# A change to a kernel

A Trainium2 kernel in raw Bass. Each change is traced through the code before it is run; then its result is given, and at the end why.

## The inputs

From the reference program:

~~~python
D_MODEL = 1024
BATCH = 1
SEQ = 256
DEPTH = 2
N_MIXERS = 2
N_SSM_LAYERS = (DEPTH + 1) // 2
N_ATTN_LAYERS = DEPTH // 2
RMS_EPS = 1e-6
SSM_GROUP = 16
SSM_GROUPS = D_MODEL // SSM_GROUP
SSM_STATE = 64
STEP_MIN = 1e-3
STEP_MAX = 1e-1
ATTN_HEAD_DIM = 64
ATTN_HEADS = D_MODEL // ATTN_HEAD_DIM
DILATED_GROUPS = ((128, 1), (512, 4), (2048, 16))
N_DIL_GROUPS = len(DILATED_GROUPS)
QKV_COLS = N_DIL_GROUPS * 3 * ATTN_HEADS * ATTN_HEAD_DIM
ATTN_BLOCK = 128
ROPE_THETA = 10000.0
PEER_HEADS = 8
PEER_N_KEYS = 128
PEER_N_EXPERTS = PEER_N_KEYS * PEER_N_KEYS
PEER_KEY_DIM = 256
PEER_HALF = PEER_KEY_DIM // 2
PEER_TOPK = 16
PEER_CHUNK = 128
kernel_name = "hybrid_s5_dilated_attn_peer"
_drawn_inputs = setup_inputs
def setup_inputs(seed: int = 0) -> dict:
    key = jax.random.key(seed)
    ks = jax.random.split(key, 20)
    f32 = jnp.float32
    nrm = jax.random.normal
    nA, nB = N_SSM_LAYERS, N_ATTN_LAYERS
    G, P, H = SSM_GROUPS, SSM_STATE, SSM_GROUP
    x = nrm(ks[0], (BATCH, SEQ, D_MODEL), f32)
    norm_mix = 1.0 + 0.02 * nrm(ks[1], (DEPTH, D_MODEL), f32)
    norm_ffn = 1.0 + 0.02 * nrm(ks[2], (DEPTH, D_MODEL), f32)
    norm_final = 1.0 + 0.02 * nrm(ks[3], (D_MODEL,), f32)
    s5_lam_re = -0.5 + 0.01 * nrm(ks[4], (nA, G, P), f32)
    s5_lam_im = jnp.pi * jnp.arange(P, dtype=f32) + 0.01 * nrm(ks[5], (nA, G, P), f32)
    s5_log_step = jax.random.uniform(ks[6], (nA, G), f32,
                                     minval=math.log(STEP_MIN), maxval=math.log(STEP_MAX))
    s5_b_re = nrm(ks[7], (nA, G, P, H), f32) * (2 * H) ** -0.5
    s5_b_im = nrm(ks[8], (nA, G, P, H), f32) * (2 * H) ** -0.5
    s5_c_re = nrm(ks[9], (nA, G, H, P), f32) * (2 * P) ** -0.5
    s5_c_im = nrm(ks[10], (nA, G, H, P), f32) * (2 * P) ** -0.5
    s5_d = nrm(ks[11], (nA, D_MODEL), f32)
    s5_w_glu = nrm(ks[12], (nA, D_MODEL, 2 * D_MODEL), f32) * D_MODEL ** -0.5
    attn_w_qkv = nrm(ks[13], (nB, D_MODEL, QKV_COLS), f32) * D_MODEL ** -0.5
    attn_w_o = nrm(ks[14], (nB, ATTN_HEADS * ATTN_HEAD_DIM, D_MODEL), f32) * (
        ATTN_HEADS * ATTN_HEAD_DIM) ** -0.5
    peer_w_q = nrm(ks[15], (DEPTH, D_MODEL, PEER_HEADS * PEER_KEY_DIM), f32) * D_MODEL ** -0.5
    peer_sub_keys = nrm(ks[16], (DEPTH, PEER_HEADS, 2, PEER_N_KEYS, PEER_HALF), f32) * PEER_HALF ** -0.5
    peer_u = nrm(ks[17], (DEPTH, PEER_N_EXPERTS, D_MODEL), f32) * D_MODEL ** -0.5
    peer_v = nrm(ks[18], (DEPTH, PEER_N_EXPERTS, D_MODEL), f32) * PEER_HEADS ** -0.5
    return {"x": x, "norm_mix": norm_mix, "norm_ffn": norm_ffn, "norm_final": norm_final,
            "s5_lam_re": s5_lam_re, "s5_lam_im": s5_lam_im, "s5_log_step": s5_log_step,
            "s5_b_re": s5_b_re, "s5_b_im": s5_b_im, "s5_c_re": s5_c_re, "s5_c_im": s5_c_im,
            "s5_d": s5_d, "s5_w_glu": s5_w_glu, "attn_w_qkv": attn_w_qkv, "attn_w_o": attn_w_o,
            "peer_w_q": peer_w_q, "peer_sub_keys": peer_sub_keys, "peer_u": peer_u,
            "peer_v": peer_v}
def setup_inputs(seed=0):
    import zlib
    import numpy as np
    out = dict(_drawn_inputs(seed))
    spreads = {}
    factors = {}
    for name, (base, spread) in spreads.items():
        noise = np.random.default_rng([zlib.crc32(name.encode()), seed]).standard_normal(out[name].shape)
        drawn = base * np.exp(spread * noise) if base else spread * noise
        out[name] = __import__('jax').numpy.asarray(drawn.astype(out[name].dtype))
    for name, factor in factors.items():
        out[name] = (out[name] * factor).astype(out[name].dtype)
    return out
~~~

## The kernel

This version passes the check below. Parts that the changes do not touch are left out, as marked.

~~~python
from collections import namedtuple
from contextlib import ExitStack
import numpy as np
import concourse.bass as bass
from concourse import mybir
F32 = mybir.dt.float32
U32 = mybir.dt.uint32
ALU = mybir.AluOpType
ACT = mybir.ActivationFunctionType
AX = mybir.AxisListType
P = 128
D = 1024
# ... lines 13 to 16 left out
GROUPS, STATE, GH = 64, 64, 16
PAIRS = GROUPS // 2
PPT = PAIRS // KT
HEADS, DH = 16, 64
DILATED = ((128, 1), (512, 4), (2048, 16))
NG = len(DILATED)
# ... lines 23 to 35 left out
NH = HEADS // 2
# ... lines 37 to 45 left out
M_AT = (0, NG * P)
M_ALL = NG * P + NG * 2 * P
# ... lines 48 to 55 left out
def build(nc, x, gains, lam, b_in, c_out, d_skip, w_glu, w_qkv, w_o, w_q, keys, experts, consts,
          masks, out):
    ctx = ExitStack()
    with ctx:
        def sb(name, shape, dt=F32):
            return ctx.enter_context(nc.sbuf_tensor(name, shape, dt))
        def sem(name):
            return ctx.enter_context(nc.semaphore(name))
# ... lines 64 to 76 left out
        rows = lay[:, :, 0].bitcast(U32)
        dots = sb("dots", [P, 2, 2])
        gelus = sb("gelus", [P, 2, 2])
        S = sb("S", [P, 2, 2, TG])
# ... lines 81 to 85 left out
        mx = sb("mx", [P, NC * HEADS])
        nmx = sb("nmx", [P, NC * HEADS])
        den = sb("den", [P, NC * HEADS])
        rden = sb("rden", [P, NC * HEADS])
        skip = sb("skip", [P, KT])
        ps = ctx.enter_context(nc.psum_tensor("ps", [P, 8, 512], F32))
# ... lines 92 to 96 left out
        def banks(a, b):
            return ps[:, a:b, :].rearrange("p b n -> p (b n)")
# ... lines 99 to 125 left out
        (lre, lim, step, xr, turn, whole, frac, sn, cs, lbre, lbim, dn, rdn, ta, tb, cre, cim,
# ... lines 127 to 147 left out
        K0 = view(area, 0, NG, 8, P)
        V0 = view(area, 3072, NG, D)
        K1 = view(area, 6144, NG, 4, P)
        V1 = view(area, 7680, NG, BLOCK)
        QT = view(area, 9216, NG, 4, P)
# ... lines 153 to 155 left out
        SS = [view(area, 10752 + 768 * i, 768) for i in range(2)]
        PT = [view(area, 12288 + 768 * i, 768) for i in range(2)]
        mask = view(area, 13824, 2 * NG * P)
# ... lines 159 to 185 left out
        var_ready = sem("var_ready")
        root_ready = sem("root_ready")
        normed = sem("normed")
        turned = sem("turned")
        hT_ready = sem("hT_ready")
        lam_dve = sem("lam_dve")
        lam_act = sem("lam_act")
        tab_dve = sem("tab_dve")
        x_ready = sem("x_ready")
        whole_ready = sem("whole_ready")
        tab_pool = sem("tab_pool")
        mg_ready = sem("mg_ready")
        tab_act = sem("tab_act")
        coef_ready = sem("coef_ready")
        c_ready = sem("c_ready")
        pool_step = sem("pool_step")
        zr_ready = sem("zr_ready")
        zi_ready = sem("zi_ready")
        z0_ready = sem("z0_ready")
        pool_prod = sem("pool_prod")
        ms_ready = sem("ms_ready")
        scanned = sem("scanned")
        cw_ready = sem("cw_ready")
        bu_ready = sem("bu_ready")
        bu_used = sem("bu_used")
        prod_ready = sem("prod_ready")
        y_ready = sem("y_ready")
        y_open = sem("y_open")
        y_base = sem("y_base")
        y_gelu = sem("y_gelu")
        sig_ready = sem("sig_ready")
        glu_done = sem("glu_done")
        q_copied = sem("q_copied")
        first_q = sem("first_q")
        score_done = sem("score_done")
        score_copied = sem("score_copied")
        best_ready = sem("best_ready")
        gate_exp = sem("gate_exp")
        sel_ready = sem("sel_ready")
        idx_ready = sem("idx_ready")
        first_rows = sem("first_rows")
        h_spread = sem("h_spread")
        hrep_ready = sem("hrep_ready")
        landed = [sem(f"landed{i}") for i in range(RING)]
        dots_ready = sem("dots_ready")
        gelu_ready = sem("gelu_ready")
        gated = sem("gated")
        s_ready = sem("s_ready")
        v_pe = sem("v_pe")
        peer_done = sem("peer_done")
        acc_roped = sem("acc_roped")
        acc_v = sem("acc_v")
        roped = sem("roped")
# ... lines 239 to 244 stand in the diff
        p_turned = sem("p_turned")
        pT_copied = sem("pT_copied")
        pv_done = sem("pv_done")
        o_scaled = sem("o_scaled")
        o_turned = sem("o_turned")
        oT_ready = sem("oT_ready")
        wo_done = sem("wo_done")
        out_ready = sem("out_ready")
        out_done = sem("out_done")
        block = ctx.enter_context(nc.Block())
        class Gather:
            def __init__(self, slot):
                self.slot, self.done = slot, 0
            def at(self, phase, n):
                if phase is None:
                    return
                end = STEPS * phase + 2 * min(n, PAIRS_G)
# ... lines 262 to 267 stand in the diff
            last_phase = ph == 2 * NC - 1 and (i > 0 or heads[1] > 1)
            return QUARTERS * ph + i + 2 + last_phase
        FIRST = [(0, 0, (h, h + 1)) for h in range(QH)]
        LAST = [(2 * NC - 1, 0, (h, h + 1)) for h in range(QH)]
        BANKS0 = (5, 6, 7, 4)
        PARTS0_AT = (4, 5, 6, 7, 9, 13, 17, 21, 25, 27, 30, 34)
        S5_AT = 10, 14, 19, 23, 28, 32, 37, 41, 46
        ON_POOL = {5: 1, 6: 1}
        ACT_TURNS = 3
        SPREAD_TO = (2, 3, 2, 3, 2, 3, 4, 2)
        SPREAD_BEHIND = (None, None, 0, 1, 2, 3, None, 4)
        TOPK_PARTS = 4
        GLU_AT, NORM1_AT, WQ_AT = 46, 51, 54
        QKV_AT = 3, 27
        PARTS_AT = (1, 3, 4, 5, 7, 8, 9, 10, 11, 13, 14, 15)
# ... lines 283 to 288 stand in the diff
        LAST_PARTS = (None, None, None, None, 5, 7, 9, 11, 14, 17, 20, 23, 25, 28, 31, 34)
        LAST_NORM = 40
        @block.sync
        def _(sp):
            def load_gain(n):
                which = n % 2
                sp.dma_start(gains_at[which][:, :],
                             gains[n:n + 1, :].to_broadcast([P, D])).then_inc(gain_in[which], 16)
            def load_keys(layer):
                sp.dma_start(keysT[:, :, :], keys[layer]).then_inc(keys_in, 16)
            sp.dma_start(small[:, 0:3, :], lam).then_inc(lam_in, 16)
            sp.dma_start(con[:, 0:C_IOTA], consts[:, 0:C_IOTA]).then_inc(ramp_in, 16)
            sp.dma_start(X[:, 0, :], x[0:P, :]).then_inc(x_in[0], 16)
            load_gain(0)
            sp.dma_start(WB.rearrange("p a b c -> p (a b c)"), b_in).then_inc(wb_in, 16)
            sp.dma_start(craw[:, :, :, :], c_out).then_inc(craw_in, 16)
            sp.dma_start(con[:, C_IOTA:C_ALL], consts[:, C_IOTA:C_ALL]).then_inc(con_in, 16)
            sp.dma_start(skip[:, :], d_skip).then_inc(skip_in, 16)
            sp.dma_start(X[:, 1, :], x[P:2 * P, :]).then_inc(x_in[1], 16)
            def weights(layer, c, first, last):
                for i in range(first, last):
                    n = item(layer, c, i)
                    if layer == 0:
                        src = w_glu[i] if i < WQ0 else w_q[0, i - WQ0]
                    elif i < WO:
                        src = w_qkv[i]
                    elif i < WQ1:
                        src = w_o[i - WO]
                    else:
                        src = w_q[1, i - WQ1]
                    if n == 1:
                        sp.wait_ge(glu_used, 2)
                    if n >= 2:
                        sp.wait_ge(w_used, n - 1)
                    sp.dma_start(wt[:, n % 2].rearrange("p k n -> p (k n)"), src).then_inc(w_in[n % 2], 16)
            def next_gain(e, n):
                sp.wait_ge(normed, e + 1)
                load_gain(n)
            for i in range(4):
                sp.dma_start(wglu[i].rearrange("p k n -> p (k n)"), w_glu[i]).then_inc(glu_in[i], 16)
            weights(0, 0, 4, 5)
            load_gain(1)
            load_keys(0)
            weights(0, 0, 5, 6)
            sp.wait_ge(glu_used, 4)
            for i in range(2):
                sp.dma_start(wq_ring[i].rearrange("p k n -> p (k n)"), w_q[0, 2 + i]).then_inc(wq_in[i], 16)
            weights(0, 1, 0, 1)
            next_gain(norm_event(0, 1, 0), 2)
            sp.wait_ge(idx_ready, event(0, QUARTERS - 1))
            weights(0, 1, 1, 8)
            next_gain(norm_event(0, 1, 1), 3)
            for c in range(NC):
                weights(1, c, 0, 8)
# ... lines 343 to 345 left out
                n = NG * P * (c + 1)
                sp.dma_start(mask[:, 0:n], masks[:, M_AT[c]:M_AT[c] + n]).then_inc(mask_in, 16)
# ... lines 348 to 354 left out
        def _(pe):
            def slot(s):
                u, second = divmod(s, 2)
                if not second:
                    return
                phase, at = divmod(s, STEPS)
                n, j = divmod(at, QUAD)
# ... lines 362 to 364 left out
                for half in range(2):
                    for i in range(2):
                        t = j - 1 + i
                        last = pe.matmul(ps[TG * t:TG * (t + 1), half, :], S[:, u % 2, i, :],
                                         ring[:, (2 * u + i) % RING, D + half * 512:D + (half + 1) * 512],
                                         start=(n == 0), stop=(n == QUADS - 1), skip_group_check=True)
                last.then_inc(v_pe, 1)
            g = Gather(slot)
            def spread_block(phase, u, bank, behind):
                j, half = divmod(u, 2)
                rows_j = slice(TG * j, TG * (j + 1))
                if behind is not None:
                    pe.wait_ge(hrep_ready, 2 * QUAD * phase + behind + 1)
                pe.matmul(ps[:, bank, :], rep[rows_j, :], H[rows_j, half * 512:(half + 1) * 512],
                          start=True, stop=True, skip_group_check=True).then_inc(h_spread, 1)
# ... lines 380 to 419 left out
            def project_turned(n, bank, second_half=None, parts=(0, 1, 2, 3), done=None, w=None,
# ... lines 421 to 424 left out
                for k in range(KT):
                    if k == KT // 2 and second_half is not None:
                        pe.wait_ge(hT_ready, second_half + 1)
                    for m in parts:
                        last = pe.matmul(ps[:, bank, m * P:(m + 1) * P], w[:, k, m * P:(m + 1) * P],
                                         hT[:, k, :], start=(opens and k == 0 and m == parts[0]),
                                         stop=(k == KT - 1), skip_group_check=True)
# ... lines 432 to 465 left out
            def score_quarter(ph, i, heads=(0, QH)):
                pe.wait_ge(q_copied, event(ph, i, heads))
                bank = 4 + i + (heads == (1, 2))
                for m in range(2 * heads[0], 2 * heads[1]):
                    last = pe.matmul(ps[:, bank, m * P:(m + 1) * P], qT[:, i % 2, m, :],
                                     keysT[:, QHP * i + m, :], start=True, stop=True,
                                     skip_group_check=True)
# ... lines 473 to 484 left out
            def s5_bu(c, k):
# ... lines 486 to 490 left out
                for r in range(2):
                    for q in range(PPT):
                        quad = slice(32 * q, 32 * (q + 1))
                        last = pe.matmul(ps[:, 4 + q, r * P:(r + 1) * P], WB[quad, k, r, :],
                                         hT[quad, k, :], start=True, stop=True, skip_group_check=True)
# ... lines 496 to 498 left out
            def s5_y(c, k):
# ... lines 500 to 507 left out
                for i, (w, m) in enumerate(((0, p1), (0, p3), (1, p2), (1, p4))):
                    for q in range(PPT):
                        last = pe.matmul(ps[32 * q:32 * (q + 1), 2, 0:P],
                                         CW[:, PPT * k + q, w, :], m[:, q, :],
                                         start=False, stop=(i == 3),
                                         skip_group_check=True)
                last.then_inc(y_ready, 1)
            def glu_first(k):
                pe.wait_ge(y_gelu, k + 1)
                for i in (2, 0, 3, 1):
                    if k == 0:
                        pe.wait_ge(glu_in[i], 16)
                    if i == 1:
                        if k + 1 < KT:
                            pe.wait_ge(y_base, k + 2)
                        last = pe.matmul(ps[:, 2, P:512], gT[:, k, :], wglu[1][:, k, 0:384], start=False,
                                         stop=(k == KT - 1), skip_group_check=True)
                        if k == KT - 1:
                            last = glu_rest(k)
                    else:
                        bank = (3, None, 0, 1)[i]
                        last = pe.matmul(ps[:, bank, :], gT[:, k, :], wglu[i][:, k, :], start=(k == 0),
                                         stop=(k == KT - 1), skip_group_check=True)
                    if k == KT - 1:
                        last.then_inc(glu_used, 1)
            def glu_rest(k):
                return pe.matmul(ps[:, 4, 0:P], gT[:, k, :], wglu[1][:, k, 384:512], start=(k == 0),
                                 stop=(k == KT - 1), skip_group_check=True)
            def first_scores():
# ... lines 537 to 539 left out
                def score(count, bank, i, parts=(0, 1, 2, 3)):
                    pe.wait_ge(q_copied, count)
                    for m in parts:
                        last = pe.matmul(ps[:, bank, m * P:(m + 1) * P], qT[:, i % 2, m, :],
                                         keysT[:, QHP * i + m, :], start=True, stop=True,
                                         skip_group_check=True)
# ... lines 546 to 555 left out
                    pe.wait_ge(wq_in[i - 2], 16)
                    project_turned(None, BANKS0[i], done=wq_used, w=wq_ring[i - 2])
                g.at(0, 1)
                score(3, BANKS0[2], 2)
                score(4, BANKS0[3], 3)
                g.at(0, 2)
                project_turned(item(0, 0, WQ0 + 1), BANKS0[1])
                g.at(0, 3)
                score(5, BANKS0[1], 1)
            def layer0(gphase, c):
                e = norm_event(0, c, 0)
                if c == 0:
                    turn_halves(H, e, 0)
                    pe.wait_ge(half_copied, 1)
                    pe.wait_ge(wb_in, 16)
                else:
                    turn(H, e)
                    g.at(gphase, S5_AT[0])
                    pe.wait_ge(hT_ready, e + 1)
                    pe.wait_ge(best_ready, event(0, 1))
                    pe.wait_ge(score_copied, 1)
                s5_bu(c, 0)
                open_y()
                for k in range(KT):
                    g.at(gphase, S5_AT[k] + (1 if k else 2))
                    if k + 1 < KT:
                        s5_bu(c, k + 1)
                    g.at(gphase, S5_AT[k] + (2 if k else 3))
                    if c == 0 and k == KT - 1:
                        pe.wait_ge(bu_used, KT)
                        for n in range(k - 1):
                            glu_rest(n)
                    if c == 0 and k:
                        glu_first(k - 1)
                    if c == 0 and k == KT - 1:
                        glu_rest(k - 1)
                    s5_y(c, k)
                if c == 0:
                    glu_first(KT - 1)
                    first_scores()
                    return
                for i in range(4):
                    g.at(gphase, GLU_AT + i)
                    if i == 0:
                        pe.wait_ge(y_gelu, KT * (c + 1))
                    project(item(0, c, GLU + i), 4 + i, gT)
                peer_scores(gphase, 0, c, NORM1_AT, WQ_AT)
            def attn_turn(n):
                m = 2 * (n // 3) + n % 3
                pe.wait_ge(roped, m + 1)
                if m >= 2:
                    pe.wait_ge(qk_copied, m - 1)
                for j in range(4):
# ... lines 609 to 622 stand in the diff
                                         skip_group_check=True)
                last.then_inc(s_done, 1)
            def attn_pt(c, half, h):
                u = HEADS * c + NH * half + h
                pe.wait_ge(p_ready, u + 1)
                if u:
                    pe.wait_ge(pT_copied, u)
                for j in range(NG * (c + 1)):
                    last = pe.transpose(ps[:, 5 + j // 4, (j % 4) * P:(j % 4 + 1) * P],
                                        SS[u % 2][:, j * P:(j + 1) * P], ident)
                last.then_inc(p_turned, 1)
            def attn_pv(c, half, h):
                u = HEADS * c + NH * half + h
                pe.wait_ge(pT_copied, u + 1)
                if h == 0 and u:
                    pe.wait_ge(o_scaled, 2 * c + half)
                n = NG * (c + 1)
                for j in range(n):
                    gr, kb = divmod(j, c + 1)
                    vv = (V0[:, gr, (NH * half + h) * DH:(NH * half + h + 1) * DH] if kb == 0 else
                          V1[:, gr, h * DH:(h + 1) * DH])
                    last = pe.matmul(ps[:, 7, h * DH:(h + 1) * DH], PT[u % 2][:, j * P:(j + 1) * P], vv,
                                     start=(j == 0), stop=(j == n - 1), skip_group_check=True)
                last.then_inc(pv_done, 1)
            def layer1(gphase, c):
                e = norm_event(1, c, 0)
                g.at(gphase, 1)
                pe.wait_ge(hrep_ready, 2 * QUAD * (gphase + 1))
                turn(H, e)
                for half in range(2):
                    base = QKV_AT[half]
                    for j in range(11):
                        g.at(gphase, base + j)
                        n = 9 * (2 * c + half) + j
                        if j < 9:
                            if j == 0 and half == 0:
                                pe.wait_ge(hT_ready, e + 1)
                            if j == 0 and half == 1:
                                pe.wait_ge(s_masked, HEADS * c + NH)
                            if j >= 2 and j % 3 == 1:
                                pe.wait_ge(acc_v, (n - 2) // 3 + 1)
                            elif j >= 2:
                                pe.wait_ge(acc_roped, 2 * ((n - 2) // 3) + (n - 2) % 3 + 1)
                            project(item(1, c, QKV + 9 * half + j), 2 + j % 2, hT)
                        if j == 2 and half == 0:
                            pe.wait_ge(best_ready, event(c + 1, 1))
                        if j >= 2 and (j - 2) % 3 < 2:
                            attn_turn(n - 2)
                    base = HEADS_AT + HALF_AT * half
                    for i in range(NH + 3):
                        g.at(gphase, base + i)
                        if i == 0:
                            pe.wait_ge(best_ready, event(c + 1, QUARTERS - 1))
                            pe.wait_ge(qk_copied, 6 * (2 * c + half + 1))
                            pe.wait_ge(acc_roped, 6 * (2 * c + half + 1))
                            pe.wait_ge(acc_v, 3 * (2 * c + half + 1))
                        if 2 <= i < NH + 2:
                            attn_pt(c, half, i - 2)
                        if i >= 3:
                            attn_pv(c, half, i - 3)
                        if i < NH:
                            attn_s(c, half, i)
                g.at(gphase, WO_AT)
                pe.wait_ge(o_scaled, 2 * (c + 1))
                for k in range(KT):
# ... lines 688 to 707 left out
        def _(act):
# ... lines 709 to 713 left out
            def slot(s):
                u, second = divmod(s, 2)
                if not second:
                    return
                phase, at = divmod(s, STEPS)
                n, j = divmod(at, QUAD)
# ... lines 720 to 739 left out
            def copy_block(phase, u, bank):
                j, half = divmod(u, 2)
                act.wait_ge(h_spread, 2 * QUAD * phase + u + 1)
                act.copy(hrep(phase, j)[:, half * 512:(half + 1) * 512], ps[:, bank, :]).then_inc(hrep_ready, 1)
# ... lines 744 to 758 left out
            def copy_turn(dst, src_ready, count, done):
                act.wait_ge(src_ready, count)
                act.copy(dst[:, :, :].rearrange("p k t -> p (k t)"), banks(2, 4)).then_inc(done, 1)
            def copy_half(half, event, use):
                if half == 0:
                    act.wait_ge(half_turned, use + 1)
                    act.copy(hT[:, 0:4, :].rearrange("p k t -> p (k t)"), ps[:, 2, :]).then_inc(half_copied, 1)
                else:
                    act.wait_ge(turned, event + 1)
                    act.copy(hT[:, 4:8, :].rearrange("p k t -> p (k t)"), ps[:, 3, :]).then_inc(hT_ready, 1)
# ... lines 769 to 784 left out
            def last_first_gates(gphase, ph, at_wq):
                for h in range(QH):
# ... lines 787 to 791 left out
                    act.copy(qT[:, 0, 2 * h:2 * h + 2].rearrange("p k t -> p (k t)"),
# ... lines 793 to 797 left out
            def copy_query(ph, i, n):
# ... lines 799 to 801 left out
                act.copy(qT[:, i % 2].rearrange("p k t -> p (k t)"),
                         ps[:, 4 + i, :]).then_inc(q_copied, 1)
            def gate_quarter(ph, i, heads=(0, QH), apart=None):
# ... lines 805 to 813 left out
                for j in range(QUAD):
                    for r in range(QUAD):
                        last = act.copy(lay[TG * r:TG * (r + 1), ph % NC, :, j, n:n + width],
                                        sel[TG * j:TG * (j + 1), :, at + width * r:at + width * (r + 1)])
                    if e == 1:
                        link(last)
                        act.copy(rows[:, 0, j, 0:width],
# ... lines 821 to 824 left out
                act.copy(rows[:, ph % NC, :, n:n + width],
# ... lines 826 to 837 left out
            def whole_turns(k):
                q = slice(PPT * k, PPT * (k + 1))
# ... lines 840 to 850 left out
            def spread_mag(k):
                if k >= 2:
                    act.wait_ge(zi_ready, k - 1)
                act.copy(MG[k % 2][:, :, 1:P], mag[:, PPT * k:PPT * (k + 1)].unsqueeze(2).to_broadcast(
                    [P, PPT, P - 1])).then_inc(mg_ready, 1)
            def table(k):
                q = slice(PPT * k, PPT * (k + 1))
# ... lines 858 to 864 left out
            def place_c():
                for w, scale in enumerate((1.0, -1.0)):
                    act.wait_ge(c_ready, w + 1)
                    for a in range(2):
                        half = slice(STATE * a, STATE * (a + 1))
# ... lines 870 to 881 left out
            def spread_step(k):
                if k:
                    act.wait_ge(scanned, k)
                act.copy(MS[:, :, 1:P], mag[:, PPT * k:PPT * (k + 1)].unsqueeze(2).to_broadcast(
                    [P, PPT, P - 1])).then_inc(ms_ready, 1)
            def first_layer0():
# ... lines 888 to 920 left out
                def copy_q(i, bank, parts=slice(0, QHP)):
                    act.copy(qT[:, i % 2, parts].rearrange("p k t -> p (k t)"),
                             ps[:, bank, P * parts.start:P * parts.stop]).then_inc(q_copied, 1)
                act.wait_ge(first_q, 1)
                copy_q(0, 4, slice(0, 2))
                act.wait_ge(z0_ready, KT)
                spread_h()
                gate_quarter(*FIRST[0])
                act.wait_ge(w_used, item(0, 0, WQ0) + 1)
                copy_q(0, BANKS0[0], slice(2, 4))
                gate_quarter(*FIRST[1])
                act.wait_ge(wq_used, 1)
                act.wait_ge(score_done, 2)
                copy_q(2, BANKS0[2])
                g.at(0, 1)
                act.wait_ge(wq_used, 2)
                copy_q(3, BANKS0[3])
                g.at(0, 3)
                act.wait_ge(w_used, item(0, 0, WQ0 + 1) + 1)
                act.wait_ge(score_done, 4)
                copy_q(1, BANKS0[1])
                for i in range(2):
                    last = act.copy(late_scores[i].rearrange("p a n -> p (a n)"), ps[:, BANKS0[2 + i], :])
                last.then_inc(score_copied, 1)
                g.at(0, PARTS0_AT[0])
                copy_turn(hT, turned, norm_event(0, 1, 0) + 1, hT_ready)
                g.at(0, PARTS0_AT[3])
                gate_quarter(0, 1, apart=(0, PARTS0_AT[3] + 1))
            def layer0(gphase, c):
                e = norm_event(0, c, 0)
                link(act.activation(MS[:, :, 0:1], ramp[:, 0:PPT].unsqueeze(2), ACT.Copy, scale=0.0))
                spread_step(0)
                g.at(gphase, S5_AT[0])
                act.wait_ge(hT_ready, e + 1)
                act.wait_ge(y_open, c + 1)
                base_y(c, 0)
                for n in range(S5_AT[0] + 1, S5_AT[KT] + 1):
                    g.at(gphase, n)
                    if n in PARTS0_AT[7::4]:
                        gate_quarter(0, PARTS0_AT.index(n) // TOPK_PARTS + 1, apart=(0, n + 1))
                    if n in S5_AT:
                        k = S5_AT.index(n) - 1
                        if k + 1 < KT:
                            spread_step(k + 1)
                        gelu_y(c, k)
                g.at(gphase, GLU_AT + 4)
                act.wait_ge(w_used, item(0, c, GLU + 4))
                act.activation(sig, banks(6, 8), ACT.Sigmoid).then_inc(sig_ready, 1)
                peer_scores(gphase, 0, c, NORM1_AT, WQ_AT)
            def exp_p(c, half, h):
                u, n = HEADS * c + NH * half + h, NG * P * (c + 1)
                act.wait_ge(nmx_ready, u + 1)
                act.activation(SS[u % 2][:, 0:n], SS[u % 2][:, 0:n], ACT.Exp, bias=nmx[:, u:u + 1],
                               scale=DH ** -0.5, accum_out=den[:, u:u + 1]).then_inc(p_ready, 1)
            def copy_pt(c, half, h):
                u, n = HEADS * c + NH * half + h, NG * P * (c + 1)
                act.wait_ge(p_turned, u + 1)
                if u >= 2:
                    act.wait_ge(pv_done, u - 1)
                act.copy(PT[u % 2][:, 0:n], banks(5, 7)[:, 0:n]).then_inc(pT_copied, 1)
            def layer1(gphase, c):
                e = norm_event(1, c, 0)
                g.at(gphase, 2)
                copy_turn(hT, turned, e + 1, hT_ready)
                for half in range(2):
                    base = QKV_AT[half]
                    for j in range(9 + 3):
                        g.at(gphase, base + j)
                        if half == 0 and base + j in PARTS_AT[3::4]:
                            gate_quarter(c + 1, PARTS_AT.index(base + j) // TOPK_PARTS + 1,
                                         apart=(gphase, base + j + 1))
                        if j >= 1 and j <= 9 and (j - 1) % 3 == 2:
                            act.wait_ge(w_used, item(1, c, QKV + 9 * half + j))
                            gr = (j - 1) // 3
                            dst = V0[:, gr, half * BLOCK:(half + 1) * BLOCK] if c == 0 else V1[:, gr, :]
                            act.copy(dst, ps[:, 2 + (j - 1) % 2, :]).then_inc(acc_v, 1)
                        if j >= 3 and (j - 3) % 3 < 2:
                            gr, k = divmod(j - 3, 3)
                            m = 6 * (2 * c + half) + 2 * gr + k
                            act.wait_ge(qk_turned, m + 1)
                            dst = (QT[:, gr] if k == 0 else
                                   K0[:, gr, 4 * half:4 * half + 4, :] if c == 0 else K1[:, gr])
                            act.copy(dst.rearrange("p m t -> p (m t)"), ps[:, 4 + m % 2, :]).then_inc(qk_copied, 1)
                    base = HEADS_AT + HALF_AT * half
                    if half == 0:
                        g.at(gphase, PARTS_AT[-1])
                        gate_quarter(c + 1, QUARTERS - 1, apart=(gphase, PARTS_AT[-1] + 1))
                    for i in range(1, NH + 3):
                        g.at(gphase, base + i)
                        if i - 1 < NH:
                            exp_p(c, half, i - 1)
                        if i >= 3:
                            copy_pt(c, half, i - 3)
                g.at(gphase, WO_AT + 1)
                copy_turn(gT, o_turned, c + 1, oT_ready)
                peer_scores(gphase, 1, c, WO_AT + 3, WO_AT + 7)
            act.wait_ge(lam_in, 16)
            act.activation(step, small[:, 2, :], ACT.Exp).then_inc(lam_act, 1)
            act.wait_ge(lam_dve, 1)
            act.activation(mag, xr, ACT.Exp).then_inc(lam_act, 1)
            act.wait_ge(lam_dve, 2)
            act.activation(sn, frac, ACT.Sin, scale=TWO_PI).then_inc(lam_act, 1)
            act.wait_ge(zeroed, 6)
            link(act.activation(absf, frac, ACT.Abs))
            act.activation(cs, absf, ACT.Sin, bias=half_pi[:, 0:1], scale=-TWO_PI).then_inc(lam_act, 1)
            root(0)
            first_layer0()
            layer0(0, 1)
            phase_end(0)
            root(norm_event(1, 0, 0))
            layer1(1, 0)
            phase_end(1)
            root(norm_event(1, 1, 0))
            layer1(2, 1)
            phase_end(2)
            last_gates()
# ... lines 1037 to 1039 left out
        def _(pool):
# ... lines 1041 to 1051 left out
            def turns(k):
                q, shape = slice(PPT * k, PPT * (k + 1)), [P, PPT, P]
                pool.tensor_tensor(sinT[:, q, :], spread(ramp, 1, shape), spread(frac[:, q], 2, shape),
                                   ALU.mult).then_inc(x_ready, 1)
            def part_of_turn(k):
                q = slice(PPT * k, PPT * (k + 1))
# ... lines 1058 to 1084 left out
            def last_state(k):
                q, end = slice(PPT * k, PPT * (k + 1)), slice(P - 1, P)
# ... lines 1087 to 1104 left out
            for s in range(2 * NC * STEPS):
                phase, at = divmod(s, STEPS)
                n, j = divmod(at, QUAD)
# ... lines 1108 to 1117 left out
                pool.indirect_dma_start(
                    ring[:, s % RING, :], None, experts[phase // NC],
                    bass.IndirectOffsetOnAxis(ap=rows[:, phase % NC, j, n:n + 1], axis=0)
                ).then_inc(landed[s % RING], 16)
        @block.vector
        def _(v):
# ... lines 1124 to 1128 left out
            def slot(s):
                u, second = divmod(s, 2)
                phase, at = divmod(s, STEPS)
                n, j = divmod(at, QUAD)
                c, b, i = phase % NC, u % 2, s % RING
                if not second:
# ... lines 1135 to 1141 left out
                last = v.tensor_tensor_reduce(ring[:, i, 0:D], ring[:, i, 0:D], hrep(phase, j),
                                              1.0, 0.0, ALU.mult, ALU.add, dots[:, b, second:second + 1])
                if not second:
# ... lines 1145 to 1147 left out
            def peer_end(phase):
# ... lines 1149 to 1153 left out
                v.tensor_tensor(X[:, c, :], X[:, c, :], banks(0, 2), ALU.add).then_inc(peer_done, 1)
# ... lines 1155 to 1172 left out
            def norm_halves(c, e):
# ... lines 1174 to 1180 left out
                for half in range(2):
                    cols = slice(half * 512, (half + 1) * 512)
# ... lines 1183 to 1185 left out
            def s5_lambda():
                v.wait_ge(lam_in, 16)
                v.wait_ge(lam_act, 1)
                v.tensor_tensor(xr, lre, step, ALU.mult).then_inc(lam_dve, 1)
                link(v.tensor_tensor(turn, lim, step, ALU.mult))
# ... lines 1191 to 1194 left out
            def s5_tables():
                v.wait_ge(ramp_in, 16)
                for k in range(1):
                    q = slice(PPT * k, PPT * (k + 1))
# ... lines 1199 to 1295 left out
            def first_layer0():
# ... lines 1297 to 1302 left out
                for half in range(2):
                    cols = slice(half * BLOCK, (half + 1) * BLOCK)
# ... lines 1305 to 1318 left out
            def layer0(gphase, c):
                for n in range(PARTS0_AT[0], S5_AT[KT] + 1):
                    g.at(gphase, n)
                    if n in PARTS0_AT:
                        i, part = divmod(PARTS0_AT.index(n), TOPK_PARTS)
# ... lines 1324 to 1338 left out
                link(v.tensor_tensor(sig, sig, banks(4, 6), ALU.mult))
# ... lines 1340 to 1368 left out
            def sum_pairs(ph, i, heads):
# ... lines 1370 to 1377 left out
                hs = slice(*heads)
                ms = slice(2 * heads[0], 2 * heads[1])
# ... lines 1380 to 1385 left out
            def best_of_sums(ph, i, heads):
                w = top_k_at(ph, i)
                cand2 = w.S2.rearrange("p (h two) n -> p h (two n)", two=2)
                hs = slice(*heads)
# ... lines 1390 to 1405 left out
            def find_experts(ph, i, heads):
                w = top_k_at(ph, i)
                e, nh = event(ph, i, heads), heads[1] - heads[0]
                ihalves = w.itopf.rearrange("p (h two) k -> p h two k", two=2)
                hs, steps = slice(*heads), slice(TOPK * heads[0], TOPK * heads[1])
                v.tensor_scalar(w.posi[:, hs], w.pos[:, hs], 4, None, ALU.logical_shift_right)
                link(v.tensor_scalar(w.posj[:, hs], w.pos[:, hs], TOPK - 1, None, ALU.bitwise_and))
                posf2 = w.posf.rearrange("p (two s) -> p two s", two=2)[:, :, steps]
                link(v.tensor_copy(posf2, w.posij[:, :, steps]))
                n = TOPK * nh
                eq = view(w.eq, 0, 2 * n, TOPK).rearrange("p (two s) k -> p two s k", two=2)
                shape = [P, 2, n, TOPK]
                link(v.tensor_tensor(eq, spread(posf2, 3, shape),
                                     iota.unsqueeze(1).unsqueeze(1).to_broadcast(shape), ALU.is_equal))
                for half in range(2):
                    eq4 = eq[:, half].rearrange("p (h k) i -> p h k i", h=nh)
                    last = v.tensor_tensor(eq4, eq4, spread(ihalves[:, hs, half, :], 2,
                                                            [P, nh, TOPK, TOPK]), ALU.mult)
                link(last)
                link(v.tensor_reduce(w.found[:, :, steps], eq, AX.X, ALU.add))
                if e > 1:
                    v.wait_ge(idx_ready, e - 1)
                v.scalar_tensor_tensor(out=sel[:, 0, steps], in0=w.found[:, 0, steps], scalar=float(NKEYS),
                                       in1=w.found[:, 1, steps], op0=ALU.mult, op1=ALU.add)
                v.wait_ge(gate_exp, e)
                link(v.tensor_reduce(w.gsum[:, hs], w.gex[:, hs], AX.X, ALU.add))
                link(v.reciprocal(w.grec[:, hs], w.gsum[:, hs]))
                v.tensor_tensor(sel[:, 1, steps].rearrange("p (h k) -> p h k", h=nh), w.gex[:, hs],
                                spread(w.grec[:, hs], 2, [P, nh, TOPK]), ALU.mult).then_inc(sel_ready, 1)
            def other_quarters(ph):
                for i in range(1, QUARTERS):
                    for part in range(TOPK_PARTS):
                        g.at(ph, LAST_PARTS[TOPK_PARTS * i + part])
                        top_k_part(ph, i, part)
            def rope(c, half, j):
                n = 9 * (2 * c + half) + j
                m = 2 * (n // 3) + n % 3
                v.wait_ge(w_used, item(1, c, QKV + 9 * half + j) + 1)
                shape = [P, NH, DH]
                acc, ra, rb, rr = [t.rearrange("p (h e) -> p h e", h=NH)
                                   for t in (ps[:, 2 + j % 2, :], RA, RB, RR[m % 2])]
                cos = con[:, C_COS + DH * c:C_COS + DH * (c + 1)]
                sin = con[:, C_SIN + DH * c:C_SIN + DH * (c + 1)]
                if m:
                    v.wait_ge(roped, m)
                v.tensor_tensor(ra, acc, spread(cos, 1, shape), ALU.mult)
                v.tensor_tensor(rb, acc, spread(sin, 1, shape), ALU.mult).then_inc(acc_roped, 1)
                v.wait_ge(acc_roped, m + 1)
                if m >= 2:
                    v.wait_ge(qk_turned, m - 1)
                lo, hi = slice(0, DH // 2), slice(DH // 2, DH)
                v.tensor_tensor(rr[:, :, lo], ra[:, :, lo], rb[:, :, hi], ALU.subtract)
                v.tensor_tensor(rr[:, :, hi], ra[:, :, hi], rb[:, :, lo], ALU.add).then_inc(roped, 1)
            def attn_mask(c, half, h):
                u, n = HEADS * c + NH * half + h, NG * P * (c + 1)
# ... lines 1461 to 1468 stand in the diff
                                ALU.mult).then_inc(nmx_ready, 1)
            def attn_scale(c, half):
                u = HEADS * c + NH * half
                v.wait_ge(pv_done, u + NH)
                v.wait_ge(p_ready, u + NH)
                link(v.reciprocal(rden[:, u:u + NH], den[:, u:u + NH]))
                v.tensor_tensor(O[:, half * BLOCK:(half + 1) * BLOCK].rearrange("p (h e) -> p h e", h=NH),
                                ps[:, 7, :].rearrange("p (h e) -> p h e", h=NH),
                                spread(rden[:, u:u + NH], 2, [P, NH, DH]), ALU.mult).then_inc(o_scaled, 1)
            def layer1(gphase, c):
                norm(gphase, 0, c, norm_event(1, c, 0), normed, h_spread, 2 * QUAD * (2 + c))
                for half in range(2):
                    base = QKV_AT[half]
                    for n in range(1 if half == 0 else base + 1, (PARTS_AT[-1] + 1, base + 11)[half]):
                        g.at(gphase, n)
                        if half == 0 and n in PARTS_AT:
                            i, part = divmod(PARTS_AT.index(n), TOPK_PARTS)
                            top_k_part(gphase, i + 1, part)
                        j = n - base - 2
                        if 0 <= j < 9 and j % 3 < 2:
                            rope(c, half, j)
                    base = HEADS_AT + HALF_AT * half
                    if half == 0:
                        v.wait_ge(mask_in, 16 * (c + 1))
                    for i in range(1, NH + 1):
                        g.at(gphase, base + i)
                        attn_mask(c, half, i - 1)
                    g.at(gphase, base + (NH + 2) + 1)
                    attn_scale(c, half)
                g.at(gphase, WO_AT + 3)
                v.wait_ge(w_used, item(1, c, WO + 2))
                v.tensor_tensor(X[:, c, :], X[:, c, :], banks(4, 6), ALU.add).then_inc(wo_done, 1)
                v.wait_ge(wo_done, c + 1)
                norm(gphase, WO_AT + 3, c, norm_event(1, c, 1), normed, None, 0)
                if c == 0:
                    top_k(gphase, WO_AT + 9, 2 + c, 0)
                    return
                for h in range(QH):
                    for part in range(TOPK_PARTS):
                        g.at(gphase, HEAD_PARTS[h][part])
                        top_k_part(LAST[h][0], 0, part, LAST[h][2])
            s5_lambda()
            s5_tables()
            v.wait_ge(x_in[0], 16)
            norm_halves(0, 0)
            first_layer0()
            norm_scale(1, norm_event(0, 1, 0), normed, h_spread, 2 * QUAD)
            top_k(None, 0, *FIRST[1])
            layer0(0, 1)
            peer_end(0)
            v.wait_ge(peer_done, 1)
            layer1(1, 0)
            peer_end(1)
            v.wait_ge(peer_done, 2)
# ... lines 1523 to 1530 left out
def _constants():
# ... lines 1532 to 1536 left out
    inv = np.float32(10000.0) ** (-np.arange(DH // 2, dtype=np.float32) / np.float32(DH // 2))
    ang = np.arange(SEQ, dtype=np.float32)[:, None] * inv.astype(np.float32)[None, :]
    for c in range(NC):
        a = np.tile(ang[c * P:(c + 1) * P], (1, 2))
        con[:, C_COS + DH * c:C_COS + DH * (c + 1)] = np.cos(a)
        con[:, C_SIN + DH * c:C_SIN + DH * (c + 1)] = np.sin(a)
    masks = np.zeros((P, M_ALL), np.float32)
    for c in range(NC):
        n = P * (c + 1)
        for g, (window, dilation) in enumerate(DILATED):
# ... lines 1547 to 1550 left out
def _layout(i):
# ... lines 1552 to 1554 left out
    step = np.repeat(i["s5_log_step"][0], STATE).reshape(GROUPS, STATE)
    lam = np.stack([by_state(i["s5_lam_re"][0]), by_state(i["s5_lam_im"][0]), by_state(step)], 1)
# ... lines 1557 to 1595 left out
~~~

## The check

Each version is built for the chip and then run in the instruction-level simulator with its race detector on. The run must end, and the outputs must be finite and agree with the reference within bounds. A version can fail by a data race, a semaphore race, a deadlock, NaN or inf, wrong values, a read of memory that it has not written, or a refusal by the build. The simulator fills memory that was never written with NaN and refuses most reads of bytes that still belong to an earlier tile.

## Change 1, to the kernel above

~~~diff
--- before.py
+++ after.py
@@ -239,6 +239,7 @@
         qk_turned = sem("qk_turned")
         qk_copied = sem("qk_copied")
         s_done = sem("s_done")
+        bank_3_left = sem("bank_3_left")
         s_masked = sem("s_masked")
         nmx_ready = sem("nmx_ready")
         p_ready = sem("p_ready")
@@ -262,6 +263,8 @@
                 while self.done < end:
                     self.slot(self.done)
                     self.done += 1
+        def score_at(c, h):
+            return (768 if c else 512) * (h % 2)
         def event(ph, i, heads=(0, QH)):
             if ph == 0 and i == 0:
                 return heads[1]
@@ -283,6 +286,9 @@
         HEADS_AT = 17
         HALF_AT = 21
         WO_AT = 49
+        HEADS_BY_TWO = (1,)
+        SCORE_ORDER = ([(i, j) for j in range(NG) for i in range(2)],
+                       [(0, 4), (1, 2), (0, 5), (1, 3), (1, 0), (0, 0), (1, 1), (0, 1), (0, 2), (1, 4), (0, 3), (1, 5)])
         HEAD_PARTS = (58, 58, 59, 59), (60, 60, 61, 61)
         HEAD_GATE = 59, 61
         LATE_AT = None, (1, 2, 4), (6, 8, 10), (14, 16, 18)
@@ -609,14 +615,36 @@
                     last = pe.transpose(ps[:, 4 + m % 2, j * P:(j + 1) * P],
                                         RR[m % 2][:, j * P:(j + 1) * P], ident)
                 last.then_inc(qk_turned, 1)
+            def attn_s_two(c, half, h):
+                u = HEADS * c + NH * half + h
+                if h:
+                    pe.wait_ge(s_masked, u)
+                for step, (second, j) in enumerate(SCORE_ORDER[c]):
+                    if c == 1 and step == 4:
+                        pe.wait_ge(bank_3_left, (NH * half + h) // 2 + 1)
+                    gr, kb = divmod(j, c + 1)
+                    rows = slice(DH * second, DH * (second + 1))
+                    at = score_at(c, h + second) + j * P
+                    kt = K0[rows, gr, 4 * half + h // 2, :] if kb == 0 else K1[rows, gr, h // 2, :]
+                    last = pe.matmul(ps[:, 2 + at // 512, at % 512:at % 512 + P],
+                                     QT[rows, gr, h // 2, :], kt, start=True, stop=True,
+                                     skip_group_check=True)
+                    if c == 1 and step == 2:
+                        last.then_inc(bank_3_left, 1)
+                    if step >= len(SCORE_ORDER[c]) - 2:
+                        last.then_inc(s_done, 1)
             def attn_s(c, half, h):
+                if c in HEADS_BY_TWO:
+                    if h % 2 == 0:
+                        attn_s_two(c, half, h)
+                    return
                 u = HEADS * c + NH * half + h
                 rows = slice(DH * (h % 2), DH * (h % 2 + 1))
                 if h >= 2 - c:
                     pe.wait_ge(s_masked, u - 1 + c)
                 for gr in range(NG):
                     for kb in range(c + 1):
-                        at = (1 - c) * 512 * (u % 2) + (gr * (c + 1) + kb) * P
+                        at = score_at(c, h) + (gr * (c + 1) + kb) * P
                         kt = K0[rows, gr, 4 * half + h // 2, :] if kb == 0 else K1[rows, gr, h // 2, :]
                         last = pe.matmul(ps[:, 2 + at // 512, at % 512:at % 512 + P],
                                          QT[rows, gr, h // 2, :], kt, start=True, stop=True,
@@ -1461,8 +1489,8 @@
                 v.wait_ge(s_done, u + 1)
                 if u >= 2:
                     v.wait_ge(p_turned, u - 1)
-                at = (1 - c) * 512 * (u % 2)
-                v.tensor_tensor_reduce(SS[u % 2][:, 0:n], banks(2, 4)[:, at:at + n], mask[:, 0:n],
+                at = score_at(c, h)
+                v.tensor_tensor_reduce(SS[u % 2][:, 0:n], banks(2, 5)[:, at:at + n], mask[:, 0:n],
                                        1.0, NEG, ALU.add, ALU.max, mx[:, u:u + 1]).then_inc(s_masked, 1)
                 v.wait_ge(s_masked, u + 1)
                 v.tensor_scalar(nmx[:, u:u + 1], mx[:, u:u + 1], -(DH ** -0.5), None,
~~~

### Trace

1. The diff, hunk by hunk.
- New semaphore `bank_3_left`.
- `score_at(c, h)`: column offset 512 or 768 times the head's parity.
- `HEADS_BY_TWO = (1,)` and two `SCORE_ORDER` lists.
- New `attn_s_two` on TensorE: writes PSUM banks 2, 3 and 4, reads QT, K0, K1, waits `s_masked` and `bank_3_left`, increments `bank_3_left` and `s_done`. `attn_s` delegates for c=1, and its c=0 offset uses `score_at`.
- `attn_mask` on VectorE reads `banks(2, 5)` at the new offset.

2. Is c=0 altered? Old offset: `(1 - c) * 512 * (u % 2)`. With u = 16c + 8·half + h, u%2 equals h%2, so `score_at(0, h)` gives 0 or 512, as before. VectorE reads `banks(2, 5)[:, at:at + 384]`, which is columns 0..383 (bank 2) or 512..895 (bank 3). The c=0 wait `s_masked >= u-1` for h>=2 stands. Same addresses and order.

3. Placement for c=1. `at = score_at(c, h + second) + j * P`; even head 0..767, odd head 768..1535. Running the list:
- step 0 (0,4): 512, bank 3; step 1 (1,2): 1024, bank 4
- step 2 (0,5): 640, bank 3; step 3 (1,3): 1152, bank 4
- step 4 (1,0): 768, bank 3; step 5 (0,0): 0, bank 2
- step 6 (1,1): 896, bank 3; step 7 (0,1): 128, bank 2
- step 8 (0,2): 256, bank 2; step 9 (1,4): 1280, bank 4
- step 10 (0,3): 384, bank 2; step 11 (1,5): 1408, bank 4

All twelve (second, j) pairs occur once, and no 128-column block crosses a bank. `divmod(j, 2)` gives gr and kb just as `gr * (c + 1) + kb` did, so the mask columns still match. For even h, `h // 2` serves both heads, and `rows` selects partitions 0..63 or 64..127 in both operands. Values agree.

4. Do two row tiles write one bank at once? The contraction is 64 rows, so heads use different row tiles; the Trainium skill's PSUM page says different row tiles may not write one bank at the same time. Bank 2 gets only second=0, bank 4 only second=1. Bank 3 gets second=0 at steps 0 and 2, then second=1 at steps 4 and 6. Between them stands `pe.wait_ge(bank_3_left, (NH * half + h) // 2 + 1)`, and the increment is attached to the step 2 matmul, so it fires on completion. Step 0 completes no later, since matmuls complete in program order. Neighbouring steps 0/1, 2/3, 4/5, 5/6 and 9/10 differ in bank.

5. Counts of `bank_3_left`: one increment per pair, only for c=1. half 0: h=0 waits 1, h=2 waits 2, h=6 waits 4; half 1: h=0 waits 5, h=6 waits 8. Each wait follows its own increment in the same queue, and no later increment has yet been issued. No hang and no ambiguous wait.

6. Does `s_done` mean the right head? Steps 10 and 11 increment once each. At step 10 the even head's last block (0,3) is done; its j = 4, 5, 0, 1, 2 came earlier. VectorE waits `s_done >= u + 1`, then reads banks 2 and 3 (0..767). Only step 11 may be in flight, and it writes bank 4. The last bank 3 write was step 6, complete before step 10. The odd head waits for one more increment, then reads banks 3 and 4. For u=16 the wait is 17: c=0 left 16 increments, so that count is exact.

7. Can the next pair overwrite a score still being read? For h=2 in half 0, u=18, `pe.wait_ge(s_masked, u)` requires heads 16 and 17 masked; `s_masked` is attached to the reduce that reads PSUM. At h=6, u=22, the same holds for 20 and 21. This also parts the previous pair's second=1 writes of bank 3 from the new step 0. At h=0 there is no such wait. In half 0, and again in half 1, step i=0 first waits `acc_roped` and `acc_v`, which cover projection reads from banks 2 and 3, and `qk_copied >= 6 * (2 * c + half + 1)` (18, then 24), which covers ScalarE's reads of banks 4 and 5.

8. Bank 4 is newly used in the heads section; who else touches it? Q/K transposes write 4 and 5, the P transposes with six blocks write 5 and 6, PV writes 7, and the expert sums write 0 and 1. The peer scores in bank 4 are released by `best_ready` at `event(c + 1, 1)`, at j=2 of half 0, before i=0. When half 1 starts its transposes into bank 4 at j=2, j=0 has waited `s_masked >= HEADS * c + NH` = 24, so head 23's read of bank 4 is over. The output projection whose sum sits in `banks(4, 6)` follows `o_scaled >= 4`, which needs every PV and so every mask. Some spread blocks go to bank 4, but `layer1` waits for `hrep_ready` at its start. Bank 4 is clear in both directions.

9. Circular wait? PE trip i=0 issues heads 0 and 1; i=1 issues none; i=2 does `attn_pt(0)`, then the pair 2,3 waiting for mask 1. Mask 1 needs `p_turned >= u0`, only earlier heads. At i=4: `attn_pt(2)` needs `pT_copied` of head 1, whose copy stands on ScalarE behind exp of head 3, hence behind mask 3. Mask 3 needs `s_done` of head 3 (issued at i=2) and `p_turned >= u0+2` (from i=3). Both are already issued. Then `attn_pv(1)` needs the same copy, and pair 4,5 waits mask 3. At i=6, pair 6,7 waits mask 5, needing transposes through head 3, issued at i=5. At i=7..10 only transposes and PV remain. The wait for even h has the old threshold, u, so PE waits for no later VectorE event than before. The interleaved expert slots precede the heads' work at every `g.at`, and PE has issued its slots of step i before waiting on mask i-1, so that order is kept.

10. SS hazards: `attn_mask` still waits `p_turned >= u-1` before writing `SS[u % 2]`, although scores are now ready sooner. QT of half 1 is rewritten by ScalarE after `qk_turned`, whose transposes follow all score matmuls on TensorE. No early overwrite.

11. Do the `start=True` flags hurt? Step 4 clears bank 3's written bits while the even head's data lies there. The PSUM page says only bits are cleared, not data, and every score matmul is a single write with no accumulation to follow.

12. Operand legality: the matmul output is 128 fp32 columns in one bank. VectorE takes one PSUM tensor and one SBUF mask; the odd head's read crosses banks 3 and 4, and the old c=1 read also crossed one bank boundary, from 2 into 3. The extent 1536 fits `banks(2, 5)`. All names are defined before use, and the local `rows` in `attn_s_two` hides nothing it needs. One more semaphore on the printed list stays below the 256 on the core, of which some are reserved.

13. Weighing: no fault was found. The riskiest new access is the odd head's write to bank 3 behind the even head's from another row tile, closed by `pe.wait_ge(bank_3_left, ...)`; next comes bank 4's reuse, closed by `qk_copied` going in and `s_masked` coming out. The hidden slot and spread lines keep a little doubt. The forecast is a pass.

Verdict before the run: it passes the check (chance of passing: 91 in 100).

### Result

The version passed the check.

## Why change 1 passed

A near version failed with a data race:

~~~text
PsumBankConflict: PSUM bank conflict (core 0): PE WRITE(ps) and the earlier DVE READ(ps) both use PSUM bank 5, partitions 0-31, and nothing orders them: the earlier instruction is DVE instruction #1536 and engine PE is only synchronized with DVE instructions through #1535.
[cut]
~~~

From that version to this one (the hunks that bear on the fault; one other is left out):

~~~diff
--- before.py
+++ after.py
@@ -240,4 +240,5 @@
         qk_copied = sem("qk_copied")
         s_done = sem("s_done")
+        bank_3_left = sem("bank_3_left")
         s_masked = sem("s_masked")
         nmx_ready = sem("nmx_ready")
@@ -264,5 +265,5 @@
                     self.done += 1
         def score_at(c, h):
-            return (1024 if c else 512) * (h % 2)
+            return (768 if c else 512) * (h % 2)
         def event(ph, i, heads=(0, QH)):
             if ph == 0 and i == 0:
@@ -287,4 +288,6 @@
         WO_AT = 49
         HEADS_BY_TWO = (1,)
+        SCORE_ORDER = ([(i, j) for j in range(NG) for i in range(2)],
+                       [(0, 4), (1, 2), (0, 5), (1, 3), (1, 0), (0, 0), (1, 1), (0, 1), (0, 2), (1, 4), (0, 3), (1, 5)])
         HEAD_PARTS = (58, 58, 59, 59), (60, 60, 61, 61)
         HEAD_GATE = 59, 61
@@ -617,16 +620,18 @@
                 if h:
                     pe.wait_ge(s_masked, u)
-                n = NG * (c + 1)
-                for j in range(n):
-                    for second in range(2):
-                        gr, kb = divmod(j, c + 1)
-                        rows = slice(DH * second, DH * (second + 1))
-                        at = score_at(c, h + second) + j * P
-                        kt = K0[rows, gr, 4 * half + h // 2, :] if kb == 0 else K1[rows, gr, h // 2, :]
-                        last = pe.matmul(ps[:, 2 + at // 512, at % 512:at % 512 + P],
-                                         QT[rows, gr, h // 2, :], kt, start=True, stop=True,
-                                         skip_group_check=True)
-                        if j == n - 1:
-                            last.then_inc(s_done, 1)
+                for step, (second, j) in enumerate(SCORE_ORDER[c]):
+                    if c == 1 and step == 4:
+                        pe.wait_ge(bank_3_left, (NH * half + h) // 2 + 1)
+                    gr, kb = divmod(j, c + 1)
+                    rows = slice(DH * second, DH * (second + 1))
+                    at = score_at(c, h + second) + j * P
+                    kt = K0[rows, gr, 4 * half + h // 2, :] if kb == 0 else K1[rows, gr, h // 2, :]
+                    last = pe.matmul(ps[:, 2 + at // 512, at % 512:at % 512 + P],
+                                     QT[rows, gr, h // 2, :], kt, start=True, stop=True,
+                                     skip_group_check=True)
+                    if c == 1 and step == 2:
+                        last.then_inc(bank_3_left, 1)
+                    if step >= len(SCORE_ORDER[c]) - 2:
+                        last.then_inc(s_done, 1)
             def attn_s(c, half, h):
                 if c in HEADS_BY_TWO:
@@ -652,5 +657,5 @@
                     pe.wait_ge(pT_copied, u)
                 for j in range(NG * (c + 1)):
-                    last = pe.transpose(ps[:, 5 + (j + 2) // 4, ((j + 2) % 4) * P:((j + 2) % 4 + 1) * P],
+                    last = pe.transpose(ps[:, 5 + j // 4, (j % 4) * P:(j % 4 + 1) * P],
                                         SS[u % 2][:, j * P:(j + 1) * P], ident)
                 last.then_inc(p_turned, 1)
@@ -1486,5 +1491,5 @@
                     v.wait_ge(p_turned, u - 1)
                 at = score_at(c, h)
-                v.tensor_tensor_reduce(SS[u % 2][:, 0:n], banks(2, 6)[:, at:at + n], mask[:, 0:n],
+                v.tensor_tensor_reduce(SS[u % 2][:, 0:n], banks(2, 5)[:, at:at + n], mask[:, 0:n],
                                        1.0, NEG, ALU.add, ALU.max, mx[:, u:u + 1]).then_inc(s_masked, 1)
                 v.wait_ge(s_masked, u + 1)
~~~

The delicate part is where the odd head's scores go. `score_at` puts them at 768 to 1535, so the pair fills banks 2, 3 and 4, while the six blocks of `attn_pt` at `5 + j // 4` fill banks 5 and 6. No mask read shares a bank with an `attn_pt` transpose.

In the near version, `1024 * (h % 2)` put odd scores at 1024 to 1791, in banks 4 and 5, and the transposes at `5 + (j + 2) // 4` also began in bank 5. `attn_pt` waits for its own head's `p_ready` and, from the second head on, for `pT_copied` of the head before. For the first head of a half, that orders it behind that head's mask and `nmx`, not behind the next head's reduce. The message fits: VectorE #1536 reads bank 5 and TensorE is synchronized through #1535. The pair is likely `attn_pt` of an even head against the mask read of the odd head after it. Disjoint columns do not help: the PSUM page counts a collision by bank and quadrant.

The move makes the two heads share bank 3 from different row tiles, which that page forbids at the same time. `last.then_inc(bank_3_left, 1)` on step 2 and the wait before step 4 part them. The even head's read of bank 3 is safe, since `s_done` first rises at step 10, after step 6, the last write there.

On a chip. No chip run of this version is shown, and a pass in the simulator leaves that open.

The trace in hindsight. Steps 3 and 4 decided it: the bank of all twelve blocks, and the wait between the row tiles in bank 3. Step 8 listed the transposes in banks 5 and 6, so the near version's fault is excluded, though without naming that `attn_pt` of the first head of a half does not wait for the next head's mask. The pass settles, for the simulator, the doubt about bank 4 and the circular wait of step 9. Step 8's words on spread blocks and the output projection, and step 9's on the slots, leaned partly on left-out lines.

To carry over. When score columns move to another PSUM bank, list every bank that the next stage writes while the following head is still being read, and check that two row tiles of one tiling mode sharing a bank and quadrant are parted by a completion wait or an explicit drain.
